# A change to a kernel

A Trainium2 kernel in raw Bass. Each change is traced through the code before it is run; then its result is given, and at the end why.

## The inputs

From the reference program:

~~~python
D_MODEL = 1024
BATCH = 1
SEQ = 256
DEPTH = 2
MEM_LEN = 256
A_HEADS = 4
A_HEAD_DIM = 64
A_WIDTH = A_HEADS * A_HEAD_DIM
CHUNK = 128
MLA_HEADS = 8
MLA_NOPE = 64
MLA_ROPE = 32
MLA_V = 64
Q_LORA = 256
KV_LORA = 128
MLA_WIDTH = MLA_HEADS * MLA_V
Q_BLOCK = 128
ROPE_BASE = 10000.0
C_WIDTH = 256
CONV_W = 3
D_WIDTH = 256
POOL_WINDOWS = (2, 4, 8, 16)
D_GROUP = D_WIDTH // len(POOL_WINDOWS)
MIX_WIDTH = A_WIDTH + MLA_WIDTH + C_WIDTH + D_WIDTH
P_A = 2 * A_WIDTH
P_B = Q_LORA + KV_LORA + MLA_ROPE
P_C = 3 * C_WIDTH
P_D = D_WIDTH
P_IN = P_A + P_B + P_C + P_D
X_HEADS = 4
X_HEAD_DIM = D_MODEL // X_HEADS
N_EXPERTS = 16
N_GROUPS = 4
EXPERTS_PER_GROUP = N_EXPERTS // N_GROUPS
TOP_K = 2
D_FF_EXPERT = 256
ALPHA = (2 * DEPTH) ** 0.25
BETA = (8 * DEPTH) ** -0.25
EPS = 1e-6
kernel_name = "hybrid_headgroup_deepnorm_moe_trunk"
~~~

The reference program's inputs, by name, type and shape:

~~~text
x: float32 [1, 256, 1024]
mem: float32 [1, 256, 1024]
positions: int32 [1, 256]
w_in: float32 [2, 1024, 1952]
gmlp_v_norm_g: float32 [2, 256]
gmlp_w_s: float32 [2, 4, 128, 128]
gmlp_b_s: float32 [2, 4, 128]
mla_q_norm_g: float32 [2, 256]
mla_w_uq: float32 [2, 256, 768]
mla_kv_norm_g: float32 [2, 128]
mla_w_ukv: float32 [2, 128, 1024]
conv_w: float32 [2, 3, 256]
pool_w: float32 [2, 4, 64, 64]
pool_scale: float32 [2, 256]
w_out: float32 [2, 1280, 1024]
ln1_g: float32 [2, 1024]
ln1_b: float32 [2, 1024]
xattn_wq: float32 [2, 1024, 1024]
xattn_wk: float32 [2, 1024, 1024]
xattn_wv: float32 [2, 1024, 1024]
xattn_wo: float32 [2, 1024, 1024]
ln2_g: float32 [2, 1024]
ln2_b: float32 [2, 1024]
router_w: float32 [1024, 16]
router_b: float32 [16]
moe_w_gate: float32 [2, 16, 1024, 256]
moe_w_up: float32 [2, 16, 1024, 256]
moe_w_down: float32 [2, 16, 256, 1024]
ln3_g: float32 [2, 1024]
ln3_b: float32 [2, 1024]
~~~

## The kernel

This version passes the check below. Parts that the changes do not touch are left out, as marked.

~~~python
from contextlib import ExitStack
import numpy as np
import concourse.bass as bass
from concourse import mybir
F32 = mybir.dt.float32
F32R = mybir.dt.float32r
BF16 = mybir.dt.bfloat16
I32 = mybir.dt.int32
ALU = mybir.AluOpType
ACT = mybir.ActivationFunctionType
AX_X = mybir.AxisListType.X
P = 128
# ... lines 13 to 21 left out
EPS = 1e-6
# ... lines 23 to 32 left out
RAW_SLOTS = 6
SPLIT_SLOTS = 2
# ... lines 35 to 38 left out
U_OUT = U_K + K_EARLY
OUT_CHUNKS = [(6, 2), (0, 2), (8, 2), (2, 2), (4, 2)]
U_K_LATE = U_OUT + len(OUT_CHUNKS)
K_UNITS = [U_K, U_K + 1, U_K + 2, U_K_LATE]
U_V = U_K_LATE + 1
U_Q = U_V + 4
U_O = U_Q + 4
U_MOE = U_O + 4
# ... lines 47 to 53 left out
def ring_jobs():
# ... lines 55 to 69 left out
    jobs += [("xc0", "act"), ("xc1", "act"), ("rt0", "act"), ("xc2", "act"), ("xc3", "dve"), ("rt1", "act")]
    jobs += [(f"gb{i}", "act") for i in range(8)]
    return jobs
def hybrid_trunk_kernel(nc, x, mem, positions, w_in, gmlp_v_norm_g, gmlp_w_s, gmlp_b_s, mla_q_norm_g,
# ... lines 74 to 76 left out
    _, SEQ, D = x.shape
    DEPTH = w_in.shape[0]
    E = router_w.shape[1]
    T = SEQ // P
    DC = D // P
    MIX = w_out.shape[1]
    YC = MIX // P
    FF = moe_w_gate.shape[3]
    QL = mla_w_uq.shape[1]
    ALPHA = float((2 * DEPTH) ** 0.25)
    assert T == 2 and DC == 8 and YC == 10 and FF == 256 and E == 16 and QL == 256
    UNITS = U_MOE + 3 * E
    PAIRS = E // 2
    MOE = expert_units(E)
# ... lines 91 to 96 stand in the diff
    INDEX = {name: i for i, (name, _) in enumerate(JOBS)}
    unit_jobs = set(IN_UNITS) | {f"xk{i}" for i in range(4)} | {f"xq{i}" for i in range(4)}
    ACT_LAYER = sum(by == "act" for _, by in JOBS)
    DVE_LAYER = sum(by == "dve" for _, by in JOBS)
    MISC_LAYER = sum(n not in unit_jobs for n, _ in JOBS)
    PRO = 1
    def emptied(name, l):
        i = INDEX[name]
        by = JOBS[i][1]
        n = sum(b == by for _, b in JOBS[:i + 1])
        return (l * ACT_LAYER + n) if by == "act" else (l * DVE_LAYER + n + PRO)
    def misc_done(name, l):
        return l * MISC_LAYER + sum(n not in unit_jobs for n, _ in JOBS[:INDEX[name] + 1]) + PRO
    def used(u, l):
# ... lines 111 to 116 stand in the diff
    with ExitStack() as ctx:
        def sb(name, shape, dt=F32):
            return ctx.enter_context(nc.sbuf_tensor(name, shape, dt))
        def sem(name):
            return ctx.enter_context(nc.semaphore(name))
        raw = sb("raw", [P, RAW_SLOTS, 2048])
        W_HI = -(-nc.sbuf_base // 32) * 32
        w_hi = sb("w_hi", [P, SPLIT_SLOTS, 2048], F32R)
        w_lo = sb("w_lo", [P, SPLIT_SLOTS, 2048], F32R)
        w_raw = nc.alloc_sbuf_tensor_at("w_raw", [P, 2 * SPLIT_SLOTS, 2048], F32, offset=W_HI)
        X = sb("X", [P, T, D])
# ... lines 128 to 132 left out
        mem_kT = sb("mem_kT", [P, T * D])
        Y_HI = -(-nc.sbuf_base // 32) * 32
        y_hi = sb("y_hi", [P, YC, SEQ], F32R)
        y_lo = sb("y_lo", [P, YC, SEQ], F32R)
        ln_w = sb("ln_w", [P, 2, D])
# ... lines 138 to 164 left out
        bn = sb("bn", [P, T, 2, 6])
        mv = sb("mv", [P, T, 2])
        lv = sb("lv", [P, T])
        lr = sb("lr", [P, T])
        minus_mean = sb("minus_mean", [P, 1])
# ... lines 170 to 172 left out
        before = sb("before", [P, P])
# ... lines 174 to 181 left out
        def rounded(name, off, *shape):
            return nc.alloc_sbuf_tensor_at(name, [P, *shape], F32R, offset=ARENA + 4 * off)
# ... lines 184 to 215 left out
            return bass.AP(v.tensor, v.offset, [list(v.ap[0]), [KEY_AT[h + 1] - KEY_AT[h], n], [1, SEQ]])
        passed = at(0, D)
        mem_in = mem_kT[:].rearrange("p (t d) -> p t d", t=T)
# ... lines 219 to 224 stand in the diff
        xprobsT = at(8192, 2, 512)
        gbc = at(0, E, SEQ)
        m_th = at(4096, 512)
# ... lines 228 to 231 left out
        xn_hi = rounded("xn_hi", 0, T, DC, P)
        xn_lo = rounded("xn_lo", 2048, T, DC, P)
# ... lines 234 to 236 left out
        to_token = rounded("to_token", 6000, PAIRS, SEQ)
# ... lines 238 to 241 left out
        quad = ctx.enter_context(nc.psum_tensor("quad", [P, 4, 512], F32))
        def bank(name):
            return ring[:, INDEX[name] % 4, :]
        def to_slot(t):
            return (y_hi, y_lo)[t][:, 4:8, :].rearrange("p a b -> p (a b)")
        def gather_bank(q, r):
            return (quad if q else ring)[:, r, :]
# ... lines 249 to 254 left out
        def of_pair(e):
            return slice(EXPERT_SLOTS * (e % 2), EXPERT_SLOTS * (e % 2) + EXPERT_SLOTS)
# ... lines 257 to 260 left out
        split_done = sem("split_done")
        unit_used = sem("unit_used")
# ... lines 263 to 265 left out
        quad_free = sem("quad_free")
# ... lines 267 to 277 left out
        ln_full = sem("ln_full")
        ln_read = sem("ln_read")
        ln_var = sem("ln_var")
        ln_rstd = sem("ln_rstd")
        ln_sum = sem("ln_sum")
        ln_stats = sem("ln_stats")
        x_ready = sem("x_ready")
# ... lines 285 to 299 left out
        y_ready = sem("y_ready")
        mem_full = sem("mem_full")
        quad_ready = sem("quad_ready")
# ... lines 303 to 314 left out
        slot_gated = sem("slot_gated")
        to_token_done = sem("to_token_done")
        to_token_moved = sem("to_token_moved")
# ... lines 318 to 323 stand in the diff
        moe_done = sem("moe_done")
        moe_tanh = sem("moe_tanh")
# ... lines 326 to 330 left out
        def gate_unit(e):
            return U_MOE + MOE.index(("g", e))
        def up_unit(e):
            return U_MOE + MOE.index(("u", e))
        def down_unit(e):
            return U_MOE + MOE.index(("d", e))
        def slot_view(u):
            k = SLOT[u]
            if k < RAW_SLOTS:
                return raw[:, k, :]
            if k >= LENT:
                return mem_kT[:] if k == LENT else lent
# ... lines 343 to 349 stand in the diff
            return (dst[:, 1 % SPLIT_SLOTS, 0:DC * KV_COLS].rearrange("p (k n) -> p k n", k=DC),
                    raw[:, 1 % RAW_SLOTS, 0:DC * 160].rearrange("p (k n) -> p k n", k=DC))
        @block.sync
# ... lines 353 to 362 stand in the diff
                elif before_me:
                    sp.wait_ge(unit_used, used(before_me[-1], l))
                elif l:
                    sp.wait_ge(unit_used, used(USERS[SLOT[u]][-1], l - 1))
                sp.sem_inc(sp_passed, 1)
                n = int(np.prod(shape))
                dst = slot_view(u)[:, 0:n].rearrange("p (a b) -> p a b", a=shape[0])
                sp.dma_start(dst, src).then_inc(raw_full[SLOT[u]], 16)
            def by_columns(w, c0, n):
                return w[:, c0:c0 + n].rearrange("(p c) n -> p c n", c=DC)
            def expert(l, e, what, u):
                if what == "d":
                    load(u, l, moe_w_down[l, e].rearrange("(c p) n -> p c n", p=P), (2, D))
# ... lines 376 to 378 left out
            for t in range(T):
                sp.dma_start(X[:, t, :], x[0, t * P:(t + 1) * P, :]).then_inc(start_full, 16)
            for l in range(DEPTH):
# ... lines 382 to 387 left out
                for i, (c0, n) in enumerate(OUT_CHUNKS):
                    src = w_out[l, c0 * P:(c0 + n) * P, :].rearrange("(c p) n -> p c n", p=P)
                    load(U_OUT + i, l, src, (n, D))
                for i in range(K_EARLY, 4):
                    load(K_UNITS[i], l, by_columns(xattn_wk[l], 256 * i, 256), (DC, 256))
                for i in range(4):
                    load(U_V + i, l, xattn_wv[l].rearrange("(p c) n -> p c n", c=DC)[:, 2 * i:2 * i + 2, :], (2, D))
# ... lines 395 to 401 left out
            for t in range(T):
                sp.wait_ge(x_ready, T + 3 * T * DEPTH - T + t + 1)
                sp.dma_start(out[0, t * P:(t + 1) * P, :], X[:, t, :]).then_inc(stored, 16)
            sp.wait_ge(stored, 16 * T)
        SMALL_LAYER = 16 * 17
        @block.gpsimd
        def _(pool):
# ... lines 409 to 444 left out
            def load_lent(l):
                if l:
                    for k in (LENT + 1, LENT):
                        pool.wait_ge(unit_used, used(USERS[k][-1], l - 1))
# ... lines 449 to 453 left out
            for l in range(DEPTH):
                def load_ln(g, b, n):
                    if n:
# ... lines 457 to 468 stand in the diff
                                                ALU.pow).then_inc(ln_rstd, 1)
                load_ln(ln1_g[l], ln1_b[l], 3 * l)
# ... lines 471 to 473 left out
                                        channel_multiplier=1).then_inc(ws_masked, 1)
                pool.wait_ge(ms_ready, l + 1)
# ... lines 476 to 495 stand in the diff
                if a == 0:
                    act.wait_ge(raw_full[SLOT[u]], landed(u, l))
                    slot_free(u, l)
                s = slice(a * n // 2, (a + 1) * n // 2)
                nc.scalar.copy(unit_slot(u, 0, n)[:, s], raw[:, SLOT[u], s]).then_inc(hi_done, 1)
# ... lines 501 to 503 left out
            def hi_rotary(l):
                act.wait_ge(raw_full[1], landed(1, l))
                slot_free(1, l)
                h, r = kv_views(w_hi)
# ... lines 508 to 511 left out
            def move(name, l, dst, src, scale=1.0, unit=None):
                if unit is None:
                    act.wait_ge(misc_ready, misc_done(name, l))
                else:
                    act.wait_ge(unit_used, used(unit, l))
# ... lines 517 to 540 left out
            with nc.allow_non_contiguous_dma(reason="small vectors, one element a partition"):
                act.dma_start(pos_i.bitcast(I32), positions[0].partition_broadcast(P)).then_inc(pre_full, 16)
                act.dma_start(freq[:, 0:1], rope_freq.rearrange("(p a) -> p a", a=1)).then_inc(pre_full, 16)
# ... lines 544 to 550 stand in the diff
                act.drain().then_inc(ln_stats, 1)
            NORMAL = 2048
            size = {1: DC * 160}
            for l in range(DEPTH):
                def ahead(u):
                    hi(u + SPLIT_SLOTS, l, size.get(u + SPLIT_SLOTS, NORMAL))
# ... lines 557 to 579 left out
                for i in range(2):
                    act.wait_ge(misc_ready, misc_done(f"kn{i}", l))
                    nc.scalar.activation(keys_of(4 * i, slice(0, 64), 2), bank2(f"kn{i}")[0:64], ACT.Copy)
                    nc.scalar.activation(keys_of(4 * i + 2, slice(0, 64), 2), bank2(f"kn{i}")[64:P],
# ... lines 584 to 631 left out
                for t in range(T):
                    for a in range(2):
                        last = nc.scalar.copy(xv[:, t, 512 * a:512 * a + 512], quad[:, 2 * t + a, :])
                last.then_inc(values_moved, 1)
                def queries(i):
                    move(f"xq{i}", l, qT[:, 2 * i:2 * i + 2, :], bank2(f"xq{i}"), scale=256.0 ** -0.5, unit=U_Q + i)
# ... lines 638 to 649 left out
                ahead(U_Q)
                queries(1)
                ahead(U_Q + 1)
                x_exps(0)
                queries(2)
                ahead(U_Q + 2)
                x_exps(1)
                queries(3)
                ahead(U_Q + 3)
# ... lines 659 to 661 left out
                for h in range(X_HEADS):
                    if h + 1 < X_HEADS:
                        x_probs_t(h + 1)
# ... lines 665 to 671 stand in the diff
                def logits_exp(t):
                    act.wait_ge(misc_ready, misc_done(f"rt{t}", l))
                    nc.scalar.activation(rt[:, 1, t, :], bank(f"rt{t}")[:, 0:E], ACT.Exp, scale=-1.0).then_inc(act_emptied, 1)
                def rows_high(t):
# ... lines 676 to 681 stand in the diff
                rows_high(1)
                logits_exp(1)
                def layer_end():
                    if l + 1 < DEPTH:
                        hi(0, l + 1, NORMAL)
                    norm_stats(2, l)
# ... lines 688 to 690 left out
                def tanh(dst, src, e, n):
                    act.wait_ge(unit_used, used(gate_unit(e), l))
                    nc.scalar.activation(dst, src, ACT.Tanh, scale=0.5).then_inc(moe_tanh, n)
                act.wait_ge(fits_ready, l + 1)
                act.sem_inc(act_passed, 1)
                with act.If(act.value_load(fits[0:1, 0:1], min_val=0, max_val=1)):
                    act.sem_inc(act_emptied, 8)
# ... lines 698 to 707 left out
                    def out_high(j):
                        act.wait_ge(half_out, l * PAIRS + (j + 1))
                        for a in range(2):
                            if a:
                                act.wait_ge(unit_used, used(down_unit(2 * j + 1), l))
                            nc.scalar.copy(y_of(y_hi, j, a),
# ... lines 714 to 719 left out
                    for b in range(4):
                        last = nc.scalar.copy(to_token[:, 2 * b:2 * b + 2, :],
                                              quad[:, b, :].rearrange("p (a b) -> p a b", a=2))
                    last.then_inc(to_token_moved, 1)
# ... lines 724 to 732 left out
                with act.Else():
# ... lines 734 to 740 left out
                    act.sem_inc(gath_act, 8)
                    act.sem_inc(to_token_moved, 1)
                    act.sem_inc(turned_moved, PAIRS)
                    act.sem_inc(out_hi, 2 * PAIRS)
                    layer_end()
        @block.vector
        def _(dve):
            def lo_half(u, l, n, a):
                dve.wait_ge(hi_done, l * (2 * U_MOE) + (2 * u + a + 1))
# ... lines 750 to 752 left out
                if a == 1:
                    low.then_inc(split_done, 1)
# ... lines 755 to 757 left out
            def lo_rotary(l):
                dve.wait_ge(hi_done, l * (2 * U_MOE) + 4)
# ... lines 760 to 763 left out
                dve.drain().then_inc(split_done, 1)
            def x_low(name, l, n, halfway=None, x_hi=x_hi, x_lo=x_lo):
                for j in range(4):
# ... lines 767 to 771 left out
                    nc.vector.tensor_tensor(x_lo[s], bank(f"{name}{j}").rearrange("p (a b) -> p a b", a=4),
                                            x_hi[s].bitcast(F32), ALU.subtract).then_inc(dve_emptied, 1)
            def split_y(c, n, src):
                nc.vector.tensor_copy(y_hi[:, c:c + n, :], src)
                dve.drain()
                nc.vector.tensor_tensor(y_lo[:, c:c + n, :], src, y_hi[:, c:c + n, :].bitcast(F32),
                                        ALU.subtract).then_inc(y_ready, 1)
                dve.drain()
            def gelu_poly(z):
                nc.vector.tensor_tensor(gt, z, z, ALU.mult)
                dve.drain()
                nc.vector.tensor_scalar(gt, gt, GELU_CUBIC, 1.0, ALU.mult, ALU.add)
                dve.drain()
                nc.vector.tensor_tensor(gt, gt, z, ALU.mult).then_inc(gelu_arg, 1)
            def gelu_end(z, n, l):
                dve.wait_ge(gelu_tanh, l * 2 + (n + 1))
                nc.vector.scalar_tensor_tensor(z, th, 1.0, z, ALU.add, ALU.mult)
                dve.drain()
            def head_max(h, l):
# ... lines 791 to 795 left out
                nc.vector.tensor_tensor(diag, diag, mask, ALU.add)
# ... lines 797 to 800 left out
            def head_norm(h, l):
                dve.wait_ge(act_emptied, emptied(f"s{h}", l))
                nc.vector.reciprocal(srec[:, h, :], ssum[:, h, :])
                dve.drain()
                nc.vector.tensor_scalar(probs[:, h % 4, 0:128], probs[:, h % 4, 0:128], srec[:, h, 0:1], None, ALU.mult)
# ... lines 806 to 852 stand in the diff
            size = {1: DC * 160}
            for l in range(DEPTH):
                def split_pair(i):
                    dve.wait_ge(misc_ready, misc_done(f"pv{i}", l))
                    src = bank(f"pv{i}")[:, 0:SEQ]
                    nc.vector.tensor_copy(y_hi[:, 2 + i, :], src)
                    dve.drain()
                    nc.vector.tensor_tensor(y_lo[:, 2 + i, :], src, y_hi[:, 2 + i, :].bitcast(F32), ALU.subtract)
                    dve.drain().then_inc(dve_emptied, 1)
                    dve.drain().then_inc(y_ready, 1)
                def ahead(u):
                    lo(u + SPLIT_SLOTS, l, size.get(u + SPLIT_SLOTS, NORMAL))
                if l == 0:
# ... lines 866 to 876 left out
                    nc.vector.tensor_scalar(a1, a1, ROUND_MAGIC, None, ALU.add)
                    dve.drain()
                    nc.vector.tensor_scalar(a1, a1, ROUND_MAGIC, None, ALU.subtract)
                    dve.drain()
                    for part in (TURN_HI, TURN_MID, TURN_LO):
                        nc.vector.scalar_tensor_tensor(a0, a1, -part, a0, ALU.mult, ALU.add)
# ... lines 883 to 896 left out
                dve.wait_ge(unit_used, used(1, l))
# ... lines 898 to 919 left out
                nc.vector.tensor_scalar(ms[:, 0:2], bank("ssq")[:, 0:2], 1.0 / QL, EPS, ALU.mult,
                                        ALU.add).then_inc(dve_emptied, 1)
                dve.wait_ge(misc_ready, misc_done("ssk", l))
                nc.vector.tensor_scalar(ms[:, 2:4], bank("ssk")[:, 0:2], 1.0 / P, EPS, ALU.mult,
                                        ALU.add).then_inc(dve_emptied, 1)
# ... lines 925 to 1023 left out
                for k in range(1, CONV_W):
                    for c in range(2):
                        nc.vector.scalar_tensor_tensor(zc[:, c, :], chp[:, c, k:k + SEQ], cw[:, c, k:k + 1], zc[:, c, :],
                                                       ALU.mult, ALU.add)
# ... lines 1028 to 1043 left out
                split_y(8, 2, th)
                split_pair(2)
                ahead(U_OUT)
# ... lines 1047 to 1053 stand in the diff
                for i in range(2, 4):
                    ahead(U_V + i)
                def x_head_max(h):
# ... lines 1057 to 1067 left out
                ahead(U_Q)
                x_head_max(0)
                ahead(U_Q + 1)
                x_head_norm(0)
                x_head_max(1)
                ahead(U_Q + 2)
# ... lines 1074 to 1078 left out
                ahead(U_Q + 3)
                for h in range(X_HEADS):
                    dve.wait_ge(act_emptied, emptied(f"cpv{h}", l))
# ... lines 1082 to 1088 stand in the diff
                    dve.wait_ge(xn_hi_done, l * T + t + 1)
                    nc.vector.tensor_tensor(xn_lo[:, t, chunks, :],
                                            X[:, t, :].rearrange("p (q c) -> p c q", c=DC)[:, chunks, :],
                                            xn_hi[:, t, chunks, :].bitcast(F32), ALU.subtract).then_inc(xn_lo_done, 1)
                rows_low(0, slice(0, DC))
                dve.wait_ge(act_emptied, emptied("rt1", l))
                score, sel, rank, weight, grp, member = (rt[:, i] for i in range(1, 7))
                nc.vector.tensor_scalar(score, score, 1.0, None, ALU.add)
# ... lines 1097 to 1100 left out
                nc.vector.tensor_tensor(sel, score, rbb, ALU.add)
# ... lines 1102 to 1104 left out
                def ranks(v, r, n):
# ... lines 1106 to 1114 left out
                    nc.vector.tensor_tensor(a, a, b, ALU.add)
                    dve.drain()
                    nc.vector.tensor_reduce(r, a, AX_X, ALU.add)
# ... lines 1118 to 1144 left out
                nc.vector.scalar_tensor_tensor(halves[:, :, 2:4], of_pairs, 0.5, halves[:, :, 0:2].bitcast(F32), ALU.mult,
                                               ALU.subtract)
# ... lines 1147 to 1149 left out
                nc.vector.scalar_tensor_tensor(place[:].rearrange("p t e -> p (t e)"),
                                               member.rearrange("p t e -> p (t e)"), -float(P), counts[:, 0:T * E],
                                               ALU.mult, ALU.add)
# ... lines 1153 to 1162 left out
                rows_low(1, slice(0, DC // 2))
                rows_low(1, slice(DC // 2, DC))
                nc.vector.tensor_scalar(fits[:], grp[:, 0, 12:13], float(EXPERT_SLOTS), None, ALU.is_le)
                dve.drain().then_inc(fits_ready, 1)
                for q in range(1, E // PER_GROUP):
                    one_hot(q)
# ... lines 1169 to 1175 stand in the diff
                with dve.If(dve.value_load(fits[0:1, 0:1], min_val=0, max_val=1)):
                    def gather_move(q):
                        for r in (1, 3):
# ... lines 1179 to 1181 left out
                    def hidden(j):
                        t = s_t[:, j % 2, :]
                        dve.wait_ge(moe_tanh, l * E + 2 * (j + 1))
                        nc.vector.scalar_tensor_tensor(t, s_th[:, j % 2, :], 1.0, ring[:, 0, 0:FF], ALU.add,
                                                       ALU.mult).then_inc(gate_read, 2)
                        dve.drain()
                        dve.wait_ge(unit_used, used(up_unit(2 * j + 1), l))
                        nc.vector.scalar_tensor_tensor(t, t, slot_gates[:, j:j + 1], ring[:, 1, 0:FF], ALU.mult,
                                                       ALU.mult).then_inc(h_ready, 2)
                    def out_low(j):
                        for a in range(2):
                            dve.wait_ge(out_hi, l * 2 * PAIRS + (2 * j + a + 1))
                            last = nc.vector.tensor_tensor(y_of(y_lo, j, a),
                                                           out_bank(j, a).rearrange("p (a b) -> p a b", a=2),
                                                           y_of(y_hi, j, a).bitcast(F32), ALU.subtract)
                        last.then_inc(out_split, 1)
# ... lines 1198 to 1219 left out
                with dve.Else():
                    def hidden(e):
# ... lines 1222 to 1224 left out
                        nc.vector.scalar_tensor_tensor(t, m_th, 1.0, g, ALU.add, ALU.mult).then_inc(gate_read, 1)
                        dve.drain()
                        dve.wait_ge(unit_used, used(up_unit(e), l))
# ... lines 1228 to 1234 left out
                        if e >= 4:
                            dve.wait_ge(unit_used, used(down_unit(e - 4), l))
                        nc.vector.tensor_copy(y_hi[:, y, :], t2)
                        dve.drain()
                        nc.vector.tensor_tensor(y_lo[:, y, :], t2, y_hi[:, y, :].bitcast(F32),
                                                ALU.subtract).then_inc(h_ready, 1)
# ... lines 1241 to 1244 left out
                    dve.sem_inc(gath_dve, 8)
                    dve.sem_inc(out_split, PAIRS)
                    layer_end()
        @block.tensor
        def _(pe):
            mm = nc.tensor.matmul
            def free(name, l):
                i = INDEX[name]
                if i >= 4:
                    last, by = JOBS[i - 4]
                    pe.wait_ge(act_emptied if by == "act" else dve_emptied, emptied(last, l))
# ... lines 1256 to 1258 left out
            def three(out, a_hi, a_lo, b_hi, b_lo, first, last):
                mm(out, a_hi, b_hi, start=first, stop=False)
                mm(out, a_hi, b_lo, start=False, stop=False)
                return mm(out, a_lo, b_hi, start=False, stop=last)
            def unit_views(u, k, n):
                return (unit_slot(u, 0, k * n).rearrange("p (k n) -> p k n", k=k),
                        unit_slot(u, 1, k * n).rearrange("p (k n) -> p k n", k=k))
            def rows_out(out, u, cols, l, n=256, x_hi=x_hi, x_lo=x_lo):
                h, lw = unit_views(u, DC, n)
# ... lines 1268 to 1270 left out
            def project(name, u, l, *x_parts):
                pe.wait_ge(split_done, split(u, l))
# ... lines 1273 to 1275 left out
                r.then_inc(unit_used, 1)
            def into_quad(a_hi, a_lo, c0, n, u, l, first, last, values=False):
                pe.wait_ge(split_done, split(u, l))
                h, lw = unit_views(u, n, D)
                for t in range(T):
                    s = slice(t * P, (t + 1) * P)
                    for k in range(n):
                        for a in range(2):
                            r = three(quad[:, 2 * t + a, :], a_hi[:, c0 + k, s], a_lo[:, c0 + k, s],
                                      h[:, k, 512 * a:512 * a + 512], lw[:, k, 512 * a:512 * a + 512],
                                      first and k == 0, last and k == n - 1)
                    if last and t == 0 and not values:
                        r.then_inc(quad_ready, 1)
                r.then_inc(unit_used, 1)
            def keep_busy(name, l, n):
                o = free(name, l)
                for _ in range(n):
                    mm(o[:, 0:P], ident[:], ident[:], start=True, stop=True)
            def transpose_x(name, l, n, tiles=range(T)):
                for j in (2 * t + i for t in tiles for i in range(2)):
# ... lines 1296 to 1300 left out
                    else:
                        if n == 0 and j % 2 == 0:
                            keep_busy(f"{name}3", l, (12, 14)[t])
                        pe.wait_ge(x_ready, l * (3 * T) + (n * T + t + 1))
# ... lines 1305 to 1310 left out
            pe.sem_inc(misc_ready, PRO)
# ... lines 1312 to 1333 left out
            for l in range(DEPTH):
# ... lines 1335 to 1346 left out
                pe.wait_ge(split_done, split(1, l))
                o = free("ckv", l)
                rows_out(o[:, 0:SEQ], 1, lambda v: v[:, 0:P], l, n=KV_COLS)
                rows_out(o[:, SEQ:], 1, lambda v: v[:, KV_COLS - P:], l, n=KV_COLS).then_inc(unit_used, 1)
                pe.wait_ge(split_done, split(2, l))
                o = free("v", l)
                h, lw = unit_views(2, DC, 256)
# ... lines 1354 to 1358 left out
                r.then_inc(unit_used, 1)
# ... lines 1360 to 1444 left out
                pe.sem_inc(pe_passed, 1)
# ... lines 1446 to 1450 left out
                def out_unit(i, need):
                    c0, n = OUT_CHUNKS[i]
                    pe.wait_ge(y_ready, l * 11 + need)
# ... lines 1454 to 1464 left out
                pe.wait_ge(quad_free, l * (3 * T) + T)
# ... lines 1466 to 1487 left out
                def queries(i):
                    project(f"xq{i}", U_Q + i, l, xb_hi, xb_lo)
# ... lines 1490 to 1499 left out
                for h in range(X_HEADS):
# ... lines 1501 to 1504 left out
                    for c in range(2):
                        for m in range(2):
# ... lines 1507 to 1527 stand in the diff
                pe.wait_ge(dve_emptied, emptied("xc3", l))
                logits(1)
                keep_busy("gb1", l, 26)
# ... lines 1531 to 1539 left out
                keep_busy("gb1", l, 7)
                def gather(q):
                    pe.wait_ge(slots_ready, l * 4 + (q + 1))
                    for r in range(4):
                        for c in range(2):
                            o = gather_bank(q, r)[:, c * 2 * P:(c + 1) * 2 * P]
                            for t in range(T):
                                sl = to_slot(t)[:, 256 * q:256 * q + 256]
                                mm(o, xn_hi[:, t, 2 * r + c, :], sl, start=t == 0, stop=False)
                                last = mm(o, xn_lo[:, t, 2 * r + c, :], sl, start=False, stop=t == T - 1)
                        last.then_inc(gathered, 1)
                def gather_first():
                    one_hot = [to_slot(t)[:, 0:256] for t in range(T)]
                    def part(k, t, x_part, first=False, last=False):
                        o = gather_bank(0, k // 2)[:, (k % 2) * 2 * P:(k % 2 + 1) * 2 * P]
                        return mm(o, x_part[:, t, k, :], one_hot[t], start=first, stop=last)
                    def but_last(k):
                        part(k, 0, xn_hi, first=True)
                        part(k, 0, xn_lo)
                        part(k, 1, xn_hi)
# ... lines 1560 to 1563 left out
                    for h in range(2):
# ... lines 1565 to 1567 left out
                        for k in (4 * h + 1, 4 * h + 3):
                            but_last(k)
                            part(k, 1, xn_lo, last=True).then_inc(gathered, 1)
                pe.wait_ge(act_emptied, emptied("rt1", l))
                gather_first()
                pe.wait_ge(quad_free, l * (3 * T) + 2 * T)
                gather(1)
                pe.wait_ge(fits_ready, l + 1)
                pe.sem_inc(pe_passed, 1)
                with pe.If(pe.value_load(fits[0:1, 0:1], min_val=0, max_val=1)):
                    pe.sem_inc(misc_ready, 8)
# ... lines 1579 to 1594 left out
                    def pair_wait(units):
                        for u in units:
                            pe.wait_ge(raw_full[SLOT[u]], landed(u, l))
                        return [slot_view(u) for u in units]
                    def project_slots(j, b, unit):
# ... lines 1600 to 1605 left out
                        r.then_inc(unit_used, 2)
# ... lines 1607 to 1619 left out
                    def down(j):
# ... lines 1621 to 1632 left out
                        r.then_inc(unit_used, 2)
                    def scatter(j):
                        pe.wait_ge(out_split, l * PAIRS + (j + 1))
                        for t in range(T):
# ... lines 1637 to 1641 left out
                            if j == PAIRS - 1 and t == 0:
                                r.then_inc(quad_ready, 1)
# ... lines 1644 to 1670 left out
                    scatter(PAIRS - 1).then_inc(moe_done, 1)
                with pe.Else():
# ... lines 1673 to 1681 left out
                    def moe_in(b, u):
                        pe.wait_ge(raw_full[SLOT[u]], landed(u, l))
# ... lines 1684 to 1688 left out
                        r.then_inc(unit_used, 1)
                    def moe_down(e):
                        u = down_unit(e)
                        pe.wait_ge(h_ready, l * E + (e + 1))
                        pe.wait_ge(raw_full[SLOT[u]], landed(u, l))
                        w = slot_view(u).rearrange("p (c n) -> p c n", c=2)
                        for t in range(T):
# ... lines 1696 to 1702 left out
                            if e == E - 1 and t == 0:
                                r.then_inc(quad_ready, 1)
                        r.then_inc(unit_used, 1)
                    pe.wait_ge(act_emptied, emptied("gb7", l))
                    pe.wait_ge(quad_free, l * (3 * T) + 2 * T)
# ... lines 1708 to 1719 left out
                    pe.sem_inc(gathered, 8)
                    pe.sem_inc(slot_gated, 1)
                    pe.sem_inc(to_token_done, 1)
                    pe.sem_inc(turned, PAIRS)
                    pe.sem_inc(half_out, PAIRS)
                    pe.drain().then_inc(moe_done, 1)
# ... lines 1726 to 1757 left out
~~~

## The check

Each version is built for the chip and then run in the instruction-level simulator with its race detector on. The run must end, and the outputs must be finite and agree with the reference within bounds. A version can fail by a data race, a semaphore race, a deadlock, NaN or inf, wrong values, a read of memory that it has not written, or a refusal by the build. The simulator fills memory that was never written with NaN and refuses most reads of bytes that still belong to an earlier tile.

## Change 1, to the kernel above

~~~diff
--- before.py
+++ after.py
@@ -91,6 +91,7 @@
     LENT = RAW_SLOTS + 2 * SPLIT_SLOTS
     RING = LENT + 2
     SLOT = [u % RAW_SLOTS for u in range(U_MOE)] + [m % RING for m in range(3 * E)]
+    SPLIT_AT = [u % SPLIT_SLOTS for u in range(U_O + 2)] + [SPLIT_SLOTS, U_O % SPLIT_SLOTS]
     USERS = [[u for u in range(UNITS) if SLOT[u] == k] for k in range(RING)]
     JOBS = ring_jobs()
     assert len(JOBS) % 4 == 0, "the banks must come round with the layer"
@@ -111,6 +112,12 @@
         return l * UNITS + (u + 1)
     def split(u, l):
         return l * U_MOE + (u + 1)
+    BY_VECTOR = (1,)
+    def norms_of(l, i, chosen):
+        return l * len(chosen) + sum(j < i for j in chosen)
+    def var_made(l, i, t):
+        return 3 * l + i + norms_of(l, i, BY_VECTOR) + (t + 1)
+    BY_SCALAR = [i for i in range(3) if i not in BY_VECTOR]
     def landed(u, l):
         users = USERS[SLOT[u]]
         return 16 * (l * len(users) + users.index(u) + 1)
@@ -219,6 +226,8 @@
         xb_hi = rounded("xb_hi", 9216, DC, SEQ)
         xb_lo = rounded("xb_lo", 0, DC, SEQ)
         kT = mem_kT[:].rearrange("p (c n) -> p c n", c=DC)
+        wx_hi = rounded("wx_hi", 9216, 2048)
+        wx_lo = rounded("wx_lo", 0, 2048)
         xv = at(2048, T, D)
         qT = at(4096, DC, SEQ)
         xprobs = at(6144, 4, 512)
@@ -318,6 +327,7 @@
         turned = sem("turned")
         turned_moved = sem("turned_moved")
         gate_read = sem("gate_read")
+        half_ready = sem("half_ready")
         half_out = sem("half_out")
         out_hi = sem("out_hi")
         out_split = sem("out_split")
@@ -343,7 +353,9 @@
             k -= RAW_SLOTS
             return w_raw[:, k // 2 + SPLIT_SLOTS * (k % 2), :]
         def unit_slot(u, part, n):
-            return (w_hi, w_lo)[part][:, u % SPLIT_SLOTS, 0:n]
+            if SPLIT_AT[u] == SPLIT_SLOTS:
+                return (wx_hi, wx_lo)[part][:, 0:n]
+            return (w_hi, w_lo)[part][:, SPLIT_AT[u], 0:n]
         KV_COLS = 192
         KV_PIECES = ((slice(0, 160), slice(0, 160)), (slice(160, 176), slice(144, 160)), (slice(176, 192), slice(128, 144)))
         def kv_views(dst):
@@ -353,10 +365,12 @@
         def _(sp):
             def load(u, l, src, shape):
                 before_me = [v for v in USERS[SLOT[u]] if v < u]
-                if SLOT[u] >= LENT and not before_me:
+                if SLOT[u] > LENT and not before_me:
+                    sp.wait_ge(unit_used, used(U_O + 2, l))
+                elif SLOT[u] == LENT and not before_me:
                     sp.wait_ge(misc_ready, misc_done("cs3", l))
                 elif SLOT[u] >= RAW_SLOTS and not before_me:
-                    last = max(v for v in range(U_MOE) if v % SPLIT_SLOTS == (SLOT[u] - RAW_SLOTS) // 2)
+                    last = max(v for v in range(U_MOE) if SPLIT_AT[v] == (SLOT[u] - RAW_SLOTS) // 2)
                     sp.wait_ge(unit_used, used(last, l))
                 elif before_me and before_me[-1] < U_MOE:
                     sp.wait_ge(split_done, split(before_me[-1], l))
@@ -457,12 +471,12 @@
                         pool.wait_ge(ln_read, 2 * T * n)
                     pool.dma_start(ln_w[:, 0, :], g.partition_broadcast(P)).then_inc(ln_full, 16)
                     pool.dma_start(ln_w[:, 1, :], b.partition_broadcast(P)).then_inc(ln_full, 16)
-                def ln_power(n):
+                def ln_power(i):
                     for t in range(T):
-                        if t == 0:
-                            pool.wait_ge(ln_var, n + 1)
+                        if t == 0 or i in BY_VECTOR:
+                            pool.wait_ge(ln_var, var_made(l, i, t))
                         else:
-                            pool.wait_ge(ln_stats, n + 1)
+                            pool.wait_ge(ln_stats, norms_of(l, i, BY_SCALAR) + 1)
                             nc.gpsimd.tensor_scalar(lv[:, 1:2], about_mean[:], 1.0 / D, EPS, ALU.mult, ALU.add)
                             pool.drain()
                         nc.gpsimd.tensor_tensor(lr[:, t:t + 1], lv[:, t:t + 1], minus_half[:, 0:1],
@@ -476,20 +490,22 @@
                 nc.gpsimd.tensor_tensor(rs[:], ms[:], minus_half[:], ALU.pow).then_inc(rs_ready, 1)
                 pool.wait_ge(vms_ready, l + 1)
                 nc.gpsimd.tensor_tensor(vrs[:], vms[:], minus_half[:, 0:2], ALU.pow).then_inc(vrs_ready, 1)
-                ln_power(3 * l)
+                ln_power(0)
                 load_ln(ln2_g[l], ln2_b[l], 3 * l + 1)
-                ln_power(3 * l + 1)
+                ln_power(1)
                 load_ln(ln3_g[l], ln3_b[l], 3 * l + 2)
                 if l + 1 < DEPTH:
                     load_small(l + 1)
-                ln_power(3 * l + 2)
+                ln_power(2)
                 if l + 1 < DEPTH:
                     load_lent(l + 1)
         @block.scalar
         def _(act):
             def slot_free(u, l):
-                if u >= SPLIT_SLOTS:
-                    act.wait_ge(unit_used, used(u - SPLIT_SLOTS, l))
+                if SPLIT_AT[u] == SPLIT_SLOTS:
+                    act.wait_ge(unit_used, used(U_Q + 3, l))
+                elif u >= SPLIT_SLOTS:
+                    act.wait_ge(unit_used, used(max(v for v in range(u) if SPLIT_AT[v] == SPLIT_AT[u]), l))
                 elif l:
                     act.wait_ge(unit_used, used(max(USERS[RAW_SLOTS + 2 * u + i][-1] for i in range(2)), l - 1))
             def hi_half(u, l, n, a):
@@ -544,7 +560,7 @@
                 act.dma_start(freq[:, 1:2], rope_sign.rearrange("(p a) -> p a", a=1)).then_inc(pre_full, 16)
             act.dma_start(rw[:], router_w.rearrange("(p c) e -> p c e", c=DC)).then_inc(rw_full, 16)
             def norm_stats(n, l):
-                act.wait_ge(ln_sum, l * 3 + (n + 1))
+                act.wait_ge(ln_sum, norms_of(l, n, BY_SCALAR) + 1)
                 nc.scalar.activation(passed, X[:, 1, :], ACT.Copy, scale=-1.0 / D, accum_out=minus_mean[:])
                 act.drain()
                 nc.scalar.activation(passed, X[:, 1, :], ACT.Square, bias=minus_mean[:], accum_out=about_mean[:])
@@ -665,7 +681,6 @@
                     move(f"cpv{h}", l, qT[:, 2 * h:2 * h + 2, :], bank2(f"cpv{h}"))
                 ahead(U_O)
                 ahead(U_O + 1)
-                norm_stats(1, l)
                 def turned_x(j):
                     t, c = j // 2, 4 * (j % 2)
                     move(f"xc{j}", l, xT[:, c:c + 4, t * P:(t + 1) * P], bank(f"xc{j}").rearrange("p (a b) -> p a b", a=4))
@@ -676,6 +691,7 @@
                     nc.scalar.copy(xn_hi[:, t], X[:, t, :].rearrange("p (q c) -> p c q", c=DC)).then_inc(xn_hi_done, 1)
                 turned_x(0)
                 turned_x(1)
+                act.wait_ge(unit_used, used(U_O + 3, l))
                 rows_high(0)
                 logits_exp(0)
                 turned_x(2)
@@ -806,47 +822,72 @@
                 nc.vector.tensor_scalar(probs[:, h % 4, 128:384], probs[:, h % 4, 128:384], srec[:, h, 1:2], None,
                                         ALU.mult)
                 dve.drain().then_inc(probs_ready, 1)
-            def layer_norm(n, l, done, count, meanwhile=None):
-                def add(t):
-                    for a in range(2):
-                        s = slice(512 * a, 512 * a + 512)
-                        nc.vector.scalar_tensor_tensor(X[:, t, s], X[:, t, s], ALPHA, quad[:, 2 * t + a, :],
-                                                       ALU.mult, ALU.add)
-                    dve.drain().then_inc(quad_free, 1)
-                    if t:
-                        dve.sem_inc(ln_sum, 1)
-                def stats(t):
-                    for a in range(2):
-                        nc.vector.bn_stats(bn[:, t, a, :], X[:, t, 512 * a:512 * a + 512])
-                    dve.drain()
-                    nc.vector.bn_aggr(mv[:, t, :], bn[:, t].rearrange("p a b -> p (a b)"))
-                    dve.drain()
-                    nc.vector.tensor_scalar(lv[:, t:t + 1], mv[:, t, 1:2], EPS, None,
-                                            ALU.add).then_inc(ln_var, 1)
-                def affine(t):
-                    dve.wait_ge(ln_rstd, l * (3 * T) + (n * T + t + 1))
-                    mean, op = (minus_mean[:], ALU.add) if t else (mv[:, t, 0:1], ALU.subtract)
-                    nc.vector.scalar_tensor_tensor(X[:, t, :], X[:, t, :], mean, ln_w[:, 0, :],
-                                                   op, ALU.mult).then_inc(ln_read, 1)
-                    dve.drain()
-                    nc.vector.scalar_tensor_tensor(X[:, t, :], X[:, t, :], lr[:, t:t + 1], ln_w[:, 1, :],
-                                                   ALU.mult, ALU.add).then_inc(ln_read, 1)
-                    dve.drain().then_inc(x_ready, 1)
-                dve.wait_ge(quad_ready, l * 3 + (n + 1))
-                add(0)
-                if meanwhile is None:
-                    stats(0)
+            def norm_add(t, a):
+                s = slice(512 * a, 512 * a + 512)
+                nc.vector.scalar_tensor_tensor(X[:, t, s], X[:, t, s], ALPHA, quad[:, 2 * t + a, :], ALU.mult, ALU.add)
+            def norm_part(t, a):
+                nc.vector.bn_stats(bn[:, t, a, :], X[:, t, 512 * a:512 * a + 512])
+            def norm_var(t):
+                dve.drain()
+                nc.vector.bn_aggr(mv[:, t, :], bn[:, t].rearrange("p a b -> p (a b)"))
+                dve.drain()
+                nc.vector.tensor_scalar(lv[:, t:t + 1], mv[:, t, 1:2], EPS, None, ALU.add).then_inc(ln_var, 1)
+            def norm_added(t):
+                for a in range(2):
+                    norm_add(t, a)
+                dve.drain().then_inc(quad_free, 1)
+            def norm_stats(t):
+                for a in range(2):
+                    norm_part(t, a)
+                norm_var(t)
+            def norm_affine(n, l, t):
+                dve.wait_ge(ln_rstd, l * (3 * T) + (n * T + t + 1))
+                by_scalar = t == 1 and n in BY_SCALAR
+                mean, op = (minus_mean[:], ALU.add) if by_scalar else (mv[:, t, 0:1], ALU.subtract)
+                nc.vector.scalar_tensor_tensor(X[:, t, :], X[:, t, :], mean, ln_w[:, 0, :], op, ALU.mult).then_inc(ln_read, 1)
+                dve.drain()
+                nc.vector.scalar_tensor_tensor(X[:, t, :], X[:, t, :], lr[:, t:t + 1], ln_w[:, 1, :],
+                                               ALU.mult, ALU.add).then_inc(ln_read, 1)
+                dve.drain().then_inc(x_ready, 1)
+            def first_norm(l, done, count, splits):
+                dve.wait_ge(quad_ready, l * 3 + 1)
+                norm_added(0)
                 dve.wait_ge(done, count)
-                add(1)
-                if meanwhile:
-                    meanwhile[0]()
-                    stats(0)
-                    meanwhile[1]()
-                dve.wait_ge(ln_full, l * 96 + 32 * (n + 1))
-                affine(0)
-                if meanwhile:
-                    meanwhile[2]()
-                affine(1)
+                norm_added(1)
+                dve.sem_inc(ln_sum, 1)
+                splits[0]()
+                norm_stats(0)
+                splits[1]()
+                dve.wait_ge(ln_full, l * 96 + 32)
+                norm_affine(0, l, 0)
+                splits[2]()
+                norm_affine(0, l, 1)
+            def second_norm(l, done, count):
+                dve.wait_ge(quad_ready, l * 3 + 2)
+                norm_added(0)
+                norm_stats(0)
+                dve.wait_ge(ln_full, l * 96 + 64)
+                norm_affine(1, l, 0)
+                dve.wait_ge(half_ready, l + 1)
+                norm_add(1, 0)
+                dve.drain()
+                norm_part(1, 0)
+                dve.wait_ge(done, count)
+                norm_add(1, 1)
+                dve.drain().then_inc(quad_free, 1)
+                norm_part(1, 1)
+                norm_var(1)
+                norm_affine(1, l, 1)
+            def third_norm(l, done, count):
+                dve.wait_ge(quad_ready, l * 3 + 3)
+                norm_added(0)
+                norm_stats(0)
+                dve.wait_ge(done, count)
+                norm_added(1)
+                dve.sem_inc(ln_sum, 1)
+                dve.wait_ge(ln_full, l * 96 + 96)
+                norm_affine(2, l, 0)
+                norm_affine(2, l, 1)
             dve.sem_inc(x_ready, T)
             dve.sem_inc(dve_emptied, PRO)
             NORMAL = 2048
@@ -1047,7 +1088,7 @@
                 split_pair(3)
                 for u in range(U_OUT + 1, U_K_LATE - 1):
                     ahead(u)
-                layer_norm(0, l, unit_used, used(U_K_LATE - 1, l),
+                first_norm(l, unit_used, used(U_K_LATE - 1, l),
                            (lambda: ahead(U_K_LATE - 1), lambda: ahead(U_K_LATE), lambda: ahead(U_V)))
                 ahead(U_V + 1)
                 x_low("xb", l, 2, None, xb_hi, xb_lo)
@@ -1082,7 +1123,7 @@
                     split_y(2 * h, 2, qT[:, 2 * h:2 * h + 2, :])
                 for i in range(2):
                     ahead(U_O + i)
-                layer_norm(1, l, unit_used, used(U_O + 3, l))
+                second_norm(l, unit_used, used(U_O + 3, l))
                 dve.wait_ge(misc_ready, misc_done("xc3", l))
                 nc.vector.tensor_copy(xT[:, 4:8, P:2 * P], bank("xc3").rearrange("p (a b) -> p a b", a=4)).then_inc(dve_emptied, 1)
                 def rows_low(t, chunks):
@@ -1169,7 +1210,7 @@
                 def layer_end():
                     if l + 1 < DEPTH:
                         lo_half(0, l + 1, NORMAL, 0)
-                    layer_norm(2, l, moe_done, l + 1)
+                    third_norm(l, moe_done, l + 1)
                     if l + 1 < DEPTH:
                         x_low("xa", l + 1, 0, lambda: lo_half(0, l + 1, NORMAL, 1))
                         lo_rotary(l + 1)
@@ -1507,21 +1548,41 @@
                             r = mm(o[:, c * SEQ:(c + 1) * SEQ], xv[:, m, 256 * h + 128 * c:256 * h + 128 * c + P],
                                    xprobsT[:, h % 2, 256 * m:256 * m + 256], start=m == 0, stop=m == 1)
                     r.then_inc(misc_ready, 1)
-                for i in range(4):
+                pe.wait_ge(y_ready, l * 11 + 8)
+                into_quad(y_hi, y_lo, 0, 2, U_O, l, True, False)
+                def x_out(i, k, t, a):
+                    s = slice(t * P, (t + 1) * P)
+                    c = slice(512 * a, 512 * a + 512)
+                    h, lw = unit_views(U_O + i, 2, D)
+                    return three(quad[:, 2 * t + a, :], y_hi[:, 2 * i + k, s], y_lo[:, 2 * i + k, s], h[:, k, c], lw[:, k, c],
+                                 False, i == 3 and k == 1)
+                for i in range(1, 4):
                     pe.wait_ge(y_ready, l * 11 + (8 + i))
-                    into_quad(y_hi, y_lo, 2 * i, 2, U_O + i, l, i == 0, i == 3)
+                    pe.wait_ge(split_done, split(U_O + i, l))
+                    for k in range(2):
+                        for a in range(2):
+                            r = x_out(i, k, 0, a)
+                r.then_inc(quad_ready, 1)
+                for i in range(1, 4):
+                    for k in range(2):
+                        r = x_out(i, k, 1, 0)
+                r.then_inc(half_ready, 1)
+                for i in range(1, 4):
+                    for k in range(2):
+                        r = x_out(i, k, 1, 1)
+                    r.then_inc(unit_used, 1)
                 def logits(t):
                     o = free(f"rt{t}", l)
                     for k in range(DC):
                         r = mm(o[:, 0:E], xT[:, k, t * P:(t + 1) * P], rw[:, k, :], start=k == 0, stop=k == DC - 1)
                     r.then_inc(misc_ready, 1)
-                keep_busy("xc2", l, 19)
                 transpose_x("xc", l, 2, (0,))
                 keep_busy("xc2", l, 4)
                 if l == 0:
                     pe.wait_ge(rw_full, 16)
                 pe.wait_ge(act_emptied, emptied("xc1", l))
                 logits(0)
+                keep_busy("xc2", l, 7)
                 transpose_x("xc", l, 2, (1,))
                 keep_busy("rt1", l, 3)
                 pe.wait_ge(act_emptied, emptied("xc2", l))
~~~

### Trace

1. Hunks in order.
- `SPLIT_AT` adds a third split slot.
- `norms_of`, `var_made`, `BY_VECTOR` and `BY_SCALAR` renumber `ln_var`, `ln_sum` and `ln_stats`.
- `wx_hi`/`wx_lo` alias arena words 9216 and 0, 2048 words each.
- Semaphore `half_ready` is new.
- `unit_slot`, SP `load` and ACT `slot_free` follow `SPLIT_AT`.
- Pool's `ln_power` takes the norm index.
- ACT drops `norm_stats(1, l)` and gains a wait before `rows_high(0)`.
- DVE splits `layer_norm` into three functions.
- PE reorders the last projection over `quad`, and moves and shortens `keep_busy`.

2. Slot table. `range(U_O + 2)` gives entries up to U_O+1, then 2 for U_O+2 and `U_O % 2` for U_O+3. The length is U_O+4 = U_MOE, so every split unit has an entry. `lo`/`hi` reach at most U_O+1+2 = U_O+3, so no index is out of range. `wx_hi[:, 0:n]` is 2-D like `w_hi[:, k, 0:n]`, F32R, and ends at word 11264 exactly as `xb_hi` does.

3. `slot_free`. For an ordinary u ≥ 2, the maximum earlier unit in the same slot is u-2, as before. For U_O+3 it is U_O, since U_O+2 sits elsewhere. For U_O+2 it waits `used(U_Q + 3, l)`. Units 0 and 1 keep the cross-layer wait.

4. Are the `wx` bytes free when written? The named tenants are `xb_hi` and `xb_lo`, read by `project(f"xq{i}", U_Q + i, ...)`, whose last matmul carries `unit_used`. The Trainium skill's TensorE page says matmuls start and complete in program order, so `used(U_Q + 3)` covers all four. DVE writes `wx_lo` after `hi_done`, which follows ACT's wait. `xv` (2048), `qT` (4096), `xprobs` (6144) and `xprobsT` (8192 to 9216) miss both ranges. `passed = at(0, D)` would hit `wx_lo`, but its only writer in this stretch, `norm_stats(1, l)`, is gone.

5. Who takes the bytes next? `xn_hi` at 0 is written by `rows_high(0)` after ACT's new `used(U_O + 3, l)`. `lent` is defined in left-out lines; its first load waits `used(U_O + 2, l)`, later than the queries and after the last read of `wx_hi`. `LENT` keeps the `cs3` wait for `mem_kT`. Each successor is held by a printed wait.

6. Expert units over split storage. Slots 6 and 7 map to `w_raw` 0 and 2 (hi and lo of slot 0), 8 and 9 to 1 and 3. With U_O even, the last users are U_O+3 for slot 0 and U_O+1 for slot 1; with U_O odd, the two swap. PE increments `unit_used` at U_O, then at the ends of U_O+1, U_O+2 and U_O+3 in the last pass, so each threshold means that unit is finished.

7. Can late release of U_O+1 deadlock the splits? PE waits `split(U_O + 3)` before finishing U_O+1. ACT's hi for U_O+3 needs only `used(U_O)`, given at the end of `into_quad(... U_O, l, True, False)`. U_O+2 needs U_Q+3, and U_O+1 needs U_O-1 = U_Q+3. DVE does `ahead(U_O)` and `ahead(U_O + 1)` before `second_norm`. Under the old table U_O+3 would have needed U_O+1, a cycle; here the chain runs forward only.

8. Matmul accumulation. Each `quad[:, 2 * t + a, :]` is 512 fp32, one bank. `into_quad` starts all four banks at k=0 with no stop. `x_out` adds i=1..3, k=0..1 with start false, and stops at i=3, k=1. For (0,0), (0,1), (1,0) and (1,1) there are six further calls of three matmuls each, so every term occurs once. Rows `2 * i + k` run 2..7 and match the old `c0 = 2 * i`. The only start per bank precedes all adds, so no bits are cleared midway.

9. Counts on PE. `last=False` suppresses `quad_ready` in `into_quad`, and the t=0 pass adds exactly one, meeting `l * 3 + 2`. `half_ready` rises once a layer, meeting `l + 1`. Four `unit_used` increments remain.

10. Bank conflicts. After `quad_ready` DVE reads banks 0 and 1 while PE writes 2 and 3. After `half_ready` it reads bank 2 while PE's remaining work writes bank 3. Bank 3 waits for `done` = `used(U_O + 3)`. `gather(1)` reuses quad after `quad_free >= 6l + 4`; `second_norm` gives two increments, the second after both t=1 adds and a drain. `gather_first` uses `ring`. No engine pair shares a bank.

11. `ln_var` per layer: one, two, one. `var_made`: (0,0) = 4l+1; (1,0) = 4l+2; (1,1) = 4l+3; (2,0) = 4l+4, and layer 1 starts at 5. `ln_sum` and `ln_stats` now rise twice a layer, and `norms_of(l, n, BY_SCALAR) + 1` gives 2l+1 for n=0 and 2l+2 for n=2. Norm 1 takes none of them.

12. `second_norm` cycles? `norm_affine(1, l, 0)` needs `ln_rstd` 6l+3, which pool gives after `ln_var` 4l+2. Pool then waits 4l+3, produced later by DVE without waiting for 6l+4. `ln_full` 96l+64 comes from `load_ln(ln2...)`, issued before `ln_power(1)` and dependent only on norm 0's reads. `x_ready`, `ln_read` and `quad_free` still get 2, 4 and 2 per norm.

13. DVE hazards. `norm_add(1, 0)`, drain, `norm_part(1, 0)`; `norm_add(1, 1)` touches the other half, then drain, part, and `norm_var` opens with a drain. `bn_aggr` is drained before `lv` is made. Norm 1's affine reads `mv[:, 1, 0:1]`, because `by_scalar` is false for n=1, and `norm_var(1)` writes it before, with a drain behind the write. `lv[:, 1:2]` passes from pool (norm 0) to DVE through `ln_rstd`, and back through `ln_var`. `minus_mean` is untouched in norm 1.

14. Does removing ACT's `ln_sum` wait expose X? `turned_x(0)` waits `misc_ready` of xc0, which PE reaches after `x_ready` 6l+5. `rows_high(1)` follows the printed `turned_x(2)`, dependent on 6l+6 through the t=1 transposes. Pool's `load_small` still follows norm 1's `ln_read`, reachable only after ACT's hi of U_O+3. Order holds.

15. Is `xT` hit by early t=0 work? Its place is in left-out lines, but the xc transposes follow all projection matmuls on PE, so `turned_x` writes come after `wx` is dead.

16. `keep_busy("xc2", l, 7)` calls `free("xc2", l)` and precedes transposes t=1 into that bank on PE. xc0, xc1, rt0 and xc2 are four distinct banks, so ACT's reads of the first three do not touch it.

17. `first_norm` and `third_norm` repeat the old order of adds, splits, statistics and affines, with `ln_sum` after the drain. All three callers in the printed lines are renamed.

18. Weighing: no fault emerged. The riskiest access is `wx_lo`/`wx_hi` over the arena, closed by `act.wait_ge(unit_used, used(U_Q + 3, l))` at the start and `used(U_O + 2, l)` and `used(U_O + 3, l)` at the end. The residual risk is an unseen arena tenant. The forecast is that the version passes.

Verdict before the run: it passes the check (chance of passing: 88 in 100).

### Result

The version passed the check. It also gave the right result on a Trainium2 chip.

## Why change 1 passed

A near version failed with a data race:

~~~text
RaceCondition: Single-core race (core 0)
READ(X) without proper synchronization with prior op WRITE(X) which is DVE instruction #262, but this READ is only synchronized with DVE instructions through #261.
Prior Instruction I-2196 : DVE TensorScalarPtr wait:S[half_ready]>=1 out=[dt.float32@X_set+1024:[[2048, 128], [1, 512]]] in=[dt.float32@X_set+1024:[[2048, 128], [1, 512]], 1.4142135623730951, dt.float32@quad_set+1024:[[2048, 128], [1, 512]]] op0=AluOpType.mult reverse0=False op1=AluOpType.add reverse1=False apply_transpose=False is_tensor_scalar_addr=False is_scalar_tensor_tensor=True is_tensor_tensor_scan=False negate_second_output=False 
[cut]
~~~

From that version to this one:

~~~diff
--- before.py
+++ after.py
@@ -871,4 +871,5 @@
                 dve.wait_ge(half_ready, l + 1)
                 norm_add(1, 0)
+                dve.drain()
                 norm_part(1, 0)
                 dve.wait_ge(done, count)
~~~

The easiest place to break was the split addition in `second_norm`. `norm_add(1, 0)` writes `X[:, 1, 0:512]`, and `norm_part(1, 0)` reads the same 512 columns with `bn_stats` as the next Vector compute instruction. The `dve.drain()` between them keeps this right.

The near version differs only by that line. Its message names the prior write as the instruction with `wait:S[half_ready]>=1` and `out=[dt.float32@X_set+1024:...[1, 512]]`: `norm_add(1, 0)` in layer 0. The write is Vector instruction #262, and the later read is synchronized only through #261. The reader's own line is cut; it is likely the `bn_stats` of `norm_part(1, 0)`.

The rule is that queue order on the Vector engine does not order a compute instruction's read after an earlier one's write. The message applies it, and the Trainium skill's VectorE page measures stale same-engine reads on trn2 despite the automatic pipeline flush. Its PSUM page says an explicit drain waits until the engine is fully idle.

The old `layer_norm` had a drain after both halves and before `stats`. Interleaving the halves needed a new one. The second half keeps `dve.drain().then_inc(quad_free, 1)` before `norm_part(1, 1)`.

The trace in hindsight. Step 13 decided the point that the near version exposes: it lists `norm_add(1, 0)`, drain, `norm_part(1, 0)`, though it does not say what would follow without the drain. Recounted, `var_made` gives 4l+1 to 4l+4, and the last projection adds six `x_out` calls to each of the four `quad` banks. Step 15 rests on left-out lines for the place of `xT`, and step 5 for `lent`. The passing run settles these doubts, and that of an unseen arena tenant, for the checker; the chip run gave the right result.

To carry over. When a Vector routine that wrote both halves, drained, then read them is split so that each half is read right after its own write, check that an explicit drain or a wait stands between every such write and read.
